# A change to a kernel

A Trainium2 kernel in raw Bass. Each change is traced through the code before it is run; then its result is given, and at the end why.

## The inputs

From the reference program:

~~~python
D_MODEL = 1024
BATCH = 1
SEQ = 512
DEPTH = 1
GRID_W = 64
CTX_LEN = 256
D_MIX = D_MODEL
SSD_WIDTH = D_MIX // 2
SSD_HEADDIM = 64
SSD_HEADS = SSD_WIDTH // SSD_HEADDIM
SSD_GROUPS = 2
HEADS_PER_GROUP = SSD_HEADS // SSD_GROUPS
SSD_STATE = 128
SSD_CONV = 3
SSD_CHUNK = 128
XBC_WIDTH = SSD_WIDTH + 2 * SSD_GROUPS * SSD_STATE
FNET_WIDTH = D_MIX // 4
FNET_GROUPS = 4
FNET_GDIM = FNET_WIDTH // FNET_GROUPS
POOL_WINDOWS = (2, 4, 8, 16)
POOL_WIDTH = D_MIX // 4
POOL_GDIM = POOL_WIDTH // len(POOL_WINDOWS)
D_FF = 256 * ((8 * D_MODEL // 3 + 255) // 256)
FFN_CONV = 3
OFF_Z = 0
OFF_XBC = OFF_Z + SSD_WIDTH
OFF_DT = OFF_XBC + XBC_WIDTH
OFF_FNET = OFF_DT + 2 * SSD_HEADS
OFF_POOL = OFF_FNET + FNET_WIDTH
N_IN = OFF_POOL + POOL_WIDTH
ALPHA = (2.0 * DEPTH) ** 0.25
BETA = (8.0 * DEPTH) ** -0.25
EPS = 1e-6
DEPTH_2 = 2
PLE_DIM = 256
ATT_HEADS = 8
ATT_KV_HEADS = 2
HEAD_DIM = 64
Q_RANK = 256
IDX_HEADS = 8
IDX_DIM = 64
TOPK_MAX = 256
Q_BLOCK = 128
ML_HEADS = 4
def setup_inputs(seed=0):
    out = dict(first_inputs(seed))
    for name, value in second_inputs(seed + 1).items():
        if name != "x":
            out[name + "_2"] = value
    return out
def setup_inputs(seed=0):
    import zlib
    import numpy as np
    out = dict(_drawn_inputs(seed))
    spreads = {}
    factors = {'ctx': 6.95,
     'c_ctx': 5.055,
     'ssd_conv_b': 7.711,
     'ssd_d': 5.414,
     'ssd_norm_w': 2.976,
     'pool_scale': 4.839,
     'ffn_conv_b': 6.995,
     'g_mix_2': 2.675,
     'g_cq_2': 4.924,
     'g_qn_2': 8.0,
     'g_kn_2': 8.0,
     'g_ik_2': 5.038,
     'conv_b_2': 8.0,
     'i_bias_2': 64.0,
     'g_mh_2': 5.994,
     'g_ple_2': 8.0,
     'b_ple_gate_2': 8.0}
    for name, (base, spread) in spreads.items():
        noise = np.random.default_rng([zlib.crc32(name.encode()), seed]).standard_normal(out[name].shape)
        drawn = base * np.exp(spread * noise) if base else spread * noise
        out[name] = __import__('jax').numpy.asarray(drawn.astype(out[name].dtype))
    for name, factor in factors.items():
        out[name] = (out[name] * factor).astype(out[name].dtype)
    return out
~~~

## The kernel

This version passes the check below. Parts that the changes do not touch are left out, as marked.

~~~python
from contextlib import ExitStack
import numpy as np
import concourse.bass as bass
from concourse import mybir
ALU = mybir.AluOpType
ACT = mybir.ActivationFunctionType
F32 = mybir.dt.float32
I32 = mybir.dt.int32
F32R = mybir.dt.float32r
X = mybir.AxisListType.X
T = 512
TC = 256
# ... lines 13 to 30 left out
    at, n = {}, 0
    for name, w in names:
        at[name] = n
        n += w
    return at, n
def const_arrays():
    at, n = const_layout()
# ... lines 38 to 65 left out
    for g, w in enumerate((2, 4, 8, 16)):
        left = w // 2
        hi = np.minimum(pos + w - left, T)
        lo = np.maximum(pos - left, 0)
# ... lines 70 to 85 left out
    at, n = {}, 0
    for name, w in table:
        at[name] = n
# ... lines 89 to 96 left out
    def then_inc(self, h, n):
        return self
    def wait_ge(self, h, n):
        return self
# ... lines 101 to 108 left out
    def wait_ge(self, sem, value):
        if value > self.past.get(sem[0], 0):
            self.past[sem[0]] = value
            self.eng.wait_ge(sem[1], value)
# ... lines 113 to 115 left out
    def up(self, name, *key, by=1):
        self.n[name] = self.n.get(name, 0) + by
        if key:
            self.place[key] = (name, self.n[name])
        return self.handles[name], by
    def at(self, *key):
        if self.first and key not in self.place:
            return ("", None), 0
        name, value = self.place[key]
        return (name, self.handles[name]), value
# ... lines 126 to 132 left out
        self.taken, self.idle, self.age, self.clock = [0] * 8, [True] * 8, [0] * 8, 0
    def take(self, key):
        b = min((b for b in range(8) if self.idle[b]), key=lambda b: self.age[b])
        self.idle[b] = False
        self.of[key] = (b, self.taken[b])
        self.taken[b] += 1
        return self.aps[b]
    def place(self, key, b, keep=False):
# ... lines 141 to 257 left out
    def add(self, name, src, kt, w, split=True, own=False):
        t = Tile(len(self.tiles), src if type(src) is list else [src], kt, w, split, own)
        t.at, t.name = self.n_split % 2, name
# ... lines 261 to 266 left out
        self.split_at, self.half_at, self.before, self.through = {}, {}, {}, {}
        order, held, done_raw = [], {}, {}
        for n, (key, name, halves, over, ahead, who) in enumerate(self.uses):
# ... lines 270 to 290 left out
        for n, (key, name, halves, over, ahead, who) in enumerate(self.uses):
# ... lines 292 to 311 left out
def build(nc, A, out):
# ... lines 313 to 315 left out
    with ExitStack() as ctx:
# ... lines 317 to 325 left out
        up, at, now = tally.up, tally.at, tally.now
        con, par, rb, mod = sb("con", cn), sb("par", pn), sb("rb", rn), sb("mod", 96)
        fw, pw, posi = sb("fw", 128), sb("pw", 128), sb("posi", 4, I32)
# ... lines 329 to 344 left out
        def pc(name, j, w=1):
            return par[:, pat[name] + j:pat[name] + j + w]
# ... lines 347 to 349 left out
        def ps(key):
            return banks.aps[banks.of[key][0]]
# ... lines 352 to 354 left out
        def full(key):
            return handles[f"full{banks.of[key][0]}"], 1
        def free(key):
            return handles[f"free{banks.of[key][0]}"], 1
        def done(key):
            b, n = banks.of[key]
            return (f"full{b}", handles[f"full{b}"]), n + 1
        def taken(key):
            b, n = banks.of[key]
            return (f"free{b}", handles[f"free{b}"]), n + 1
# ... lines 365 to 374 left out
        early = {i: early_t[:, n * SLOT:n * SLOT + SLOT].rearrange("p (k n) -> p k n", k=8) for n, i in enumerate((0, 1, 4, 5, 2, 6, 7))}
        with ExitStack() as low:
# ... lines 377 to 383 left out
            sq1, rs1, rs2, part1 = [cut(512) for _ in range(4)], cut(512), small[:, 0:256], cut(512)
# ... lines 385 to 440 left out
        for l in range(2):
# ... lines 442 to 453 left out
            with ExitStack() as low:
                cut = Cut(sb(f"arena_f{l}", 3072, where=low), 3072)
                n.sq2, n.rs2, n.part = [cut(512) for _ in range(4)], cut(512), cut(512)
# ... lines 457 to 459 left out
                with ExitStack() as high:
                    cut = Cut(sb(f"arena_p{l}", 5120, where=high), 5120)
                    n.pw = cut(4096).rearrange("p (j t) -> p j t", j=8)
                    n.gates = cut(1024).rearrange("p (j t) -> p j t", j=2)
            n.U = [[a[:, v * 4096:(v + 1) * 4096].rearrange("p (j t) -> p j t", j=8) for v in range(2)] for a in (a0, a1)]
# ... lines 465 to 496 left out
        W = Weights()
        w_in, w_up, w_dn = A["w_in"][0], A["ffn_w_up"][0], A["ffn_w_down"][0]
        def cols_of(name, w, o, n):
            for i in n:
                W.add((*name, i), w[:, o + i * 256:o + i * 256 + 256], 8, 256)
        def ada_w(n):
            for i in n:
                W.add(("ada", i), A["w_ada"][0, :, i * 256:i * 256 + 256], 8, 256, split=False)
        def down_w(name, w, k0, kt):
            for i in range(4):
                W.add((*name, i), w[k0 * 128:(k0 + kt) * 128, i * 256:i * 256 + 256], kt, 256)
        ada_w(range(3, 4))
        W.add(("xbc", 2), w_in[:, 1024:1280], 8, 256, own=True)
        for what, i in MIXER_TILES:
            if what == "ada":
                ada_w(range(i, i + 1))
            elif what == "dft":
                W.add((what, i), A["dftl"][i], 4, 512, split=False)
            else:
                src, o = {"xbc": (w_in, 512), "fp": (w_in, 1552), "z": (w_in, 0), "wout": (A["w_out"][0], 0)}[what]
                W.add((what, i), src[:, o + i * 256:o + i * 256 + 256], 8, 256, own=True)
        cols_of(("wout",), A["w_out"][0], 0, range(2, 4))
        for kind, g in (("u", 0), ("u", 1), ("d", 0), ("u", 2), ("d", 1), ("d", 2)):
            if kind == "u":
                for jp in range(GR[g] // 2):
                    o = (sum(GR[:g]) // 2 + jp) * 256
                    W.add(("ug", g, jp), w_up[:, FF1 + o:FF1 + o + 256], 8, 256)
                    W.add(("uv", g, jp), w_up[:, o:o + 256], 8, 256)
            else:
                down_w(("dn", g), w_dn, sum(GR[:g]), GR[g])
        for l in range(2):
            w2 = A["w_in_2"][l]
            cols_of(("tok", l), w2, 0, range(1))
            for what, i in LAYER_TILES:
                if (what, i) == ("tok", 2):
                    W.add((what, l, i), [w2[:, 512:584], w2[:, 2632:2640]], 8, 80, own=True)
                else:
                    src, o = {"tok": (w2, 0), "mqk": (w2, 584), "mv": (w2, 1608), "mo": (w2, 2120), "wo": (A["w_out_2"][l], 0)}[what]
                    W.add((what, l, i), src[:, o + i * 256:o + i * 256 + 256], 8, 256, own=True)
# ... lines 536 to 541 left out
            W.add(("ple", l), [A["w_ple_2"][l][:, q * 256:q * 256 + 256] for q in range(4)], 8, 256)
            cols_of(("pg", l), A["w_ple_gate_2"][l], 0, range(4))
        for t in W.tiles:
# ... lines 545 to 547 left out
            t.hi, t.lo = [x[:, o:o + t.kt * 256].rearrange("p (k n) -> p k n", k=t.kt) for x in (wh_t, wl_t)]
        mixer, layer = [{x: list(pieces(t)) for x, t in tab.items()} for tab in (MIXER, LAYER)]
        FF_ORDER = (("ff1", 0), ("ff1", 1), ("ff2", 0), ("ff1", 2), ("ff2", 1), ("ff1", 3), ("ff2", 2), ("ff2", 3))
        CONV_AT = {u: i % 4 for i, u in enumerate(CONVS)}
        CONV_BEFORE = {u: CONVS[i - 4] if i >= 4 else None for i, u in enumerate(CONVS)}
        SCAN = (((0, 1, 2, 3, 4), (0, 1, 2, 3)), ((1, 0, 5, 4, 3), (3, 2, 1, 0)))
        ATT = [(c, p) for c in (0, 3, 2, 1) for p in range(4)]
        ATT_AT = {u: q % 2 for q, u in enumerate(ATT)}
        ATT_BEFORE = {u: ATT[q - 2] if q >= 2 else None for q, u in enumerate(ATT)}
        CHUNK_BEFORE = {0: None, 3: None, 2: 0, 1: 3}
        ROWS_AT = {j: (2 * (q % 2), 2 * (q % 2) + 1) for q, j in enumerate(LAYER_ROWS)}
        ROWS_BEFORE = {j: LAYER_ROWS[q - 2] if q >= 2 else None for q, j in enumerate(LAYER_ROWS)}
        ADA_ORDER = (0, 2, 1, 3)
        ADA_AT = {i: n % 2 for n, i in enumerate((*ADA_ORDER, *range(4, 12)))}
# ... lines 562 to 577 left out
        def restart():
            tally.n = {}
            banks.restart()
            W.restart()
        def plan():
            tensor(Seat(Counted()), Counted())
            W.plan()
# ... lines 585 to 597 left out
        def sync(e, d):
            d.dma_start(con[:, :], A["consts"]).then_inc(*up("con", "con", by=16))
            d.dma_start(h_t[:, 2048:4096], A["x"][:, 4:8, :].rearrange("p j t -> p (j t)")).then_inc(*up("x1", "x1", by=16))
            d.dma_start(par[:, :], A["params"]).then_inc(*up("par", "par", by=16))
            def ahead(i):
                v = A["w_ada"][0, :, i * 256:i * 256 + 256].rearrange("(k p) n -> p k n", p=128)
                d.dma_start(early[i], v).then_inc(*up(f"ada{i}", "early", i, by=16))
            def load(s):
                if s.i >= NSLOT:
                    b = W.tiles[s.i - NSLOT]
                    if b.split:
                        e.wait_ge(*at("lo", b.name, 0))
                        if b.w > 128:
                            e.wait_ge(*at("lo", b.name, 1))
# ... lines 612 to 614 left out
                for q, src in enumerate(s.srcs):
                    w = src.shape[1]
                    to = s.ap[:, 2 * q:2 * q + 2, :] if s.name[0] == "ple" else s.ap[:, :, o:o + w]
                    d.dma_start(to, src.rearrange("(k p) n -> p k n", p=128)).then_inc(*up(f"slot{s.i % NSLOT}", "load", s.name, by=16))
# ... lines 619 to 621 left out
            load(W.named["xbc", 2])
# ... lines 623 to 625 left out
            load(W.named["ada", 3])
            d.dma_start(dtraw, w_in[:, 1536:1552].rearrange("(k p) n -> p k n", p=128)).then_inc(*up("dtw", "dtw", by=16))
            ahead(6)
            ahead(7)
            d.dma_start(rb[:, :], A["rows"]).then_inc(*up("row", "row", by=16))
            d.dma_start(fw3, A["fnet_w"]).then_inc(*up("fw", "fw", by=16))
            d.dma_start(pw3, A["pool_w"]).then_inc(*up("pw", "pw", by=16))
            d.dma_start(posi[:, :], A["positions"]).then_inc(*up("pos", "pos", by=16))
            e.wait_ge(*done(("var", "c")))
            d.dma_start(con1, A["consts1"]).then_inc(*up("con1", "con1", by=16))
            for s in W.tiles[2:]:
                load(s)
                if s.name[0] == "tok" and s.name[2] == 1:
                    l = s.name[1]
# ... lines 640 to 648 stand in the diff
                b = banks.take(key) if where is None else banks.place(key, where, keep)
                e.wait_ge(*vacant(key))
                if not keep and where is None:
                    banks.drop(key)
                return b
            def use(key, name, halves, over=True, ahead=3, who="vec"):
                W.uses.append((key, name, halves, over, ahead, who))
            def product(key, name, hf, x2, n=T, xk=None, m=128, ks=None, over=True, who="vec", keep=False, ahead=3, step=None,
                        where=None):
                s = W.named[name]
                a, ks = 128 * hf, list(ks or range(s.kt))
                if step != 1:
                    use(key, name, (hf,), over, ahead, who)
                    take(key, keep, where)
                    e.wait_ge(*at("lo", name, hf))
                b = ps(key)
                for k in ks if step is None else ks[4 * step:4 * step + 4]:
                    if xk is not None:
                        e.wait_ge(*at(*xk, k))
                    t.matmul(b[0:m, 0:n], s.hi[:, k, a:a + m], x2[0][:, k, :], start=k == ks[0], stop=False)
                    t.matmul(b[0:m, 0:n], s.hi[:, k, a:a + m], x2[1][:, k, :], start=False, stop=False)
# ... lines 670 to 675 stand in the diff
                    use(key, name, (hf,))
                else:
                    use(key, name, (hf,), True, 0)
                    take(key, keep, where)
                    e.wait_ge(*at("lo", name, hf))
                b, a = ps(key), 128 * hf
                for k in ks[4 * second:4 * second + 4]:
                    if xk is not None:
                        e.wait_ge(*at(*xk, k))
                    t.matmul(b[:, :], s.hi[:, k, a:a + 128], x2[0][:, k, :], start=k == ks[0], stop=False)
                    t.matmul(b[:, :], s.hi[:, k, a:a + 128], x2[1][:, k, :], start=False, stop=False)
                    i = t.matmul(b[:, :], s.lo[:, k, a:a + 128], x2[0][:, k, :], start=False, stop=k == ks[7])
                if second:
                    i.then_inc(*full(key))
            def product_t(key, name, c, xk=None, over=False, ahead=3, where=None):
                s = W.named[name]
                halves = (0, 1) if s.w > 128 else (0,)
                use(key, name, halves, over, ahead)
                b = take(key, where=where)
                for hf in halves:
                    e.wait_ge(*at("lo", name, hf))
                x0, x1 = [x[:, :, c * 128:c * 128 + 128] for x in (xh, xl)]
                for k in range(8):
# ... lines 699 to 701 left out
                    t.matmul(b[:, 0:s.w], x0[:, k, :], s.lo[:, k, 0:s.w], start=False, stop=False)
                    i = t.matmul(b[:, 0:s.w], x1[:, k, :], s.hi[:, k, 0:s.w], start=False, stop=k == 7)
                i.then_inc(*full(key))
            def turn(key, pieces, wait=None, w=128, where=None):
# ... lines 706 to 708 left out
                for n, src in enumerate(pieces):
# ... lines 710 to 712 left out
            def ada(i, half, where=None):
# ... lines 714 to 720 left out
                else:
                    s = W.named["ada", 2 * i + half]
                    src = s.ap
                    use(key, s.name, (), ahead=0)
# ... lines 725 to 757 left out
            def square(tag, j, b, sq, n=T):
# ... lines 759 to 761 left out
                if j < 7:
                    i.then_inc(*up("read", "sqread", tag, j))
# ... lines 764 to 781 left out
            for kind, k, where in mixer["tensor"]:
# ... lines 783 to 809 left out
                elif kind == "dec":
                    b = take(key, where=where[0])
                    e.wait_ge(*at("dta"))
                    for i, m in enumerate((ule, uge, cc("ugt"), cc("ult"), ones)):
# ... lines 814 to 830 left out
                elif kind == "token":
                    s, = k
                    name = ("dft", s)
                    use(key, name, (), ahead=0)
# ... lines 835 to 838 left out
                    for i in range(2):
                        for c in range(4):
                            e.wait_ge(*taken(("feat", c)))
                            j = t.matmul(ps(("token", i))[:, :], fA[:, c, i, s, :], W.named[name].ap[:, c, :],
# ... lines 843 to 853 left out
                elif kind == "groups":
# ... lines 855 to 857 left out
                    if i == 6:
                        e.wait_ge(*at("pw"))
# ... lines 860 to 939 left out
            def sums(tag, rows):
                b = ps(("parts", tag))
                for j in rows:
                    o = 32 * (j % 2)
                    e.wait_ge(*at("W", tag))
# ... lines 945 to 948 left out
                    i.then_inc(*(up("read", "sqread", tag, j) if j < 7 else full(("parts", tag))))
# ... lines 950 to 978 left out
            def up1(g):
                if g == 0:
                    first = [(kind, 0, jl) for jl in range(2) for kind in ("ug", "uv")]
                    for key in first:
                        use(key, (key[0], 0, 0), (key[2],), who="vec" if key == first[0] else "pool")
                        take(key, keep=True)
                    spin(ps(first[0]), 4)
                    for k in range(8):
                        e.wait_ge(*at("xl", "f", k))
                        for key in first:
                            s, c = W.named[key[0], 0, 0], slice(128 * key[2], 128 * key[2] + 128)
                            e.wait_ge(*at("lo", s.name, key[2]))
                            t.matmul(ps(key)[:, :], s.hi[:, k, c], xh[:, k, :], start=k == 0, stop=False)
                            t.matmul(ps(key)[:, :], s.hi[:, k, c], xl[:, k, :], start=False, stop=False)
                            i = t.matmul(ps(key)[:, :], s.lo[:, k, c], xh[:, k, :], start=False, stop=k == 7)
# ... lines 994 to 1015 left out
            def first_rows(l, rows):
                s = W.named["tok", l, 0]
                first = [("tok", l, 0, c) for c in range(4)]
                if rows[0] == 0:
                    for c, key in enumerate(first):
                        use(key, s.name, (0, 1), c == 3, 0)
# ... lines 1022 to 1024 left out
                    for hf in range(2):
                        e.wait_ge(*at("lo", s.name, hf))
                for i in rows:
                    e.wait_ge(*at("xl", f"g{l}", i))
                    for c, key in enumerate(first):
                        x0, x1 = [x[:, i, c * 128:c * 128 + 128] for x in (xh, xl)]
                        t.matmul(ps(key)[:, 0:256], x0, s.hi[:, i, :], start=i == 0, stop=False)
                        t.matmul(ps(key)[:, 0:256], x0, s.lo[:, i, :], start=False, stop=False)
# ... lines 1033 to 1036 left out
            for l in range(2):
                n = layers[l]
                layer_mixer(e, t, l, part, product, product_t, turn, take, spread, first_rows)
                for j in range(8):
                    if j < 4:
                        part(("wo", l, j), ("wo", l, j // 2), j % 2, n.U[0], 1, xk=("u2", l, "m"))
                        banks.drop(("wo", l, j))
                    else:
                        product(("wo", l, j), ("wo", l, j // 2), j % 2, n.U[0])
# ... lines 1046 to 1061 left out
                def down2(g):
                    for j in range(8):
                        product(("ff2", l, g, j), ("ff2", l, g, j // 2), j % 2, n.U[g % 2], xk=("u2", l, g), who="pool")
# ... lines 1065 to 1078 left out
                banks.drop(("parts", ("p", l)))
                s = W.named["ple", l]
                for j in PLE_ROWS:
                    key, q, c = ("pw", l, j), j // 2, slice(128 * (j % 2), 128 * (j % 2) + 128)
                    use(key, s.name, (j % 2,))
                    b = take(key)
                    e.wait_ge(*at("lo", s.name, j % 2))
                    e.wait_ge(*at("pTl", l))
                    for k in range(2):
                        t.matmul(b[:, :], s.hi[:, 2 * q + k, c], xh[:, k, :], start=k == 0, stop=False)
                        t.matmul(b[:, :], s.hi[:, 2 * q + k, c], xl[:, k, :], start=False, stop=False)
                        i = t.matmul(b[:, :], s.lo[:, 2 * q + k, c], xh[:, k, :], start=False, stop=k == 1)
                    i.then_inc(*full(key))
# ... lines 1092 to 1097 stand in the diff
                        for i in range(4):
                            square("g1", i, b, n.sq2)
                    if l == 0 and j == 6:
                        use(("pg", l, j), ("pg", l, 3), (1,), False)
                        first_rows(1, range(3))
                if l == 0:
                    for i, rows in ((4, (3,)), (5, (4, 5)), (6, (6,)), (7, (7,))):
                        square("g1", i, b, n.sq2)
                        first_rows(1, rows)
                    banks.drop(("parts", "g1"))
        def layer_mixer(e, t, l, part, product, product_t, turn, take, spread, first_rows):
            n = layers[l]
            for kind, k, where in layer["tensor"]:
# ... lines 1111 to 1184 left out
                elif kind == "pv":
# ... lines 1186 to 1197 left out
                    if p < 3:
                        j.then_inc(*up("read", "PTread", l, c, p))
# ... lines 1200 to 1207 left out
                elif kind == "gT":
                    e.wait_ge(*at("gate", l))
                    for i, src in enumerate((n.gi, n.g[2])):
# ... lines 1211 to 1233 left out
                elif kind == "num":
# ... lines 1235 to 1243 left out
                    for i, hh in enumerate(two):
# ... lines 1245 to 1248 left out
                    for i, hh in enumerate(two):
# ... lines 1250 to 1252 left out
                    if j < 3:
                        d.then_inc(*up("read", "Dread", l, P, j))
# ... lines 1255 to 1269 left out
                elif kind == "wo":
                    j, = k
                    part(key, ("wo", l, j // 2), j % 2, n.U[0], 0, where[0], xk=("u2", l, "m"), keep=True)
        def scalar(e, a):
            def high(key):
                for name, hf in W.split_at.get(key, ()):
                    high_half(name, hf)
            def high_half(name, hf):
                s, b = W.named[name], W.before[name, hf]
                e.wait_ge(*at("load", name))
                if b is not None:
                    e.wait_ge(*done(W.through[b][0]))
                c = W.columns(name, hf)
# ... lines 1283 to 1312 left out
            def statistics(tag):
                rows_of(("parts", tag), partf, scale=1.0 / 1024)
                e.wait_ge(*at("var1", tag))
                a.activation(roots[:, 0:4], st[:, :, 2], ACT.Sqrt, bias=eps[:, 0:1]).then_inc(*up("act", "root1", tag))
                rows_of(("dl", tag), rsf)
                e.wait_ge(*at("var2", tag))
                a.activation(roots[:, 4:8], var_f, ACT.Sqrt, bias=eps[:, 0:1]).then_inc(*up("act", "root2", tag))
            def root(tag, rs, n=T):
                e.wait_ge(*done(("var", tag)))
                a.activation(rs[:, 0:n], ps(("var", tag))[:, 0:n], ACT.Sqrt, bias=eps[:, 0:1], scale=1.0 / 1024).then_inc(*free(("var", tag)))
            def center(tag, j):
                return at("center", tag, j) if j < 7 else taken(("mean", tag))
            def shifted(tag, src, hi, bias):
                for j in range(8):
                    e.wait_ge(*at("scaled", tag, j))
                    a.activation(hi[:, j, :], src[:, j, :], ACT.Identity, bias=bias(j)).then_inc(*up("act", "xh", tag, j))
            def feed(tag, j, wait, g, sq, into, busy, mine=True):
# ... lines 1330 to 1333 left out
                a.activation(into[:, j, :], h[:, j, :], ACT.Copy, scale=pc(g[0], 8 * g[1] + j)).then_inc(*up("act", "xh", tag, j))
            a.dma_start(h_t[:, 0:2048], A["x"][:, 0:4, :].rearrange("p j t -> p (j t)")).then_inc(*up("x", "x", by=16))
            a.dma_start(hc, A["ctx"]).then_inc(*up("cx", "cx", by=16))
            e.wait_ge(*at("eps"))
            e.wait_ge(*at("par"))
            a.activation(csil[:, :, 0], pc("c", 0, 8), ACT.Silu).then_inc(*up("act", "csil"))
            a.activation(csil[:, :, 1], pc("c_ctx", 0, 8), ACT.Silu).then_inc(*up("act", "csil"))
# ... lines 1341 to 1352 left out
            root("c", rs2, TC)
            def modulated(tag, js, src, hi, w):
                e.wait_ge(*at("mod", 2 + js[0] // 4))
                e.wait_ge(*taken(("adaT", js[0] // 4)))
                for j in js:
                    if j % 2 == 0:
                        e.wait_ge(*at("normed", tag, j))
                        a.activation(src[:, j, :], src[:, j, :], ACT.Identity, bias=mod3[:, j, w:w + 1],
# ... lines 1361 to 1373 left out
            for kind, k, where in mixer["scalar"]:
# ... lines 1375 to 1377 left out
                elif kind == "xa":
# ... lines 1379 to 1383 left out
                    a.activation(acc[CONV_AT[j, w]][:, 0:n], ps(key)[:, 0:n], ACT.Identity, bias=pc("ssd_conv_b", j),
                                 scale=pc("ssd_conv_w", 8 + j)).then_inc(*up("act", "xa", j, w))
# ... lines 1386 to 1425 left out
                elif kind == "go":
# ... lines 1427 to 1430 left out
                    else:
                        out_of(key, mix[:, 6 + s, :], scale=pc("pool_scale", s))
# ... lines 1433 to 1437 left out
                elif kind == "sq":
# ... lines 1439 to 1445 left out
                    a.activation(ssq[:, 8 + 2 * c:10 + 2 * c], ssq[:, 2 * c:2 * c + 2], ACT.Sqrt, bias=eps[:, 0:1],
# ... lines 1447 to 1471 left out
            for j in range(8):
                e.wait_ge(*(at("scaled", "f", j) if j < 7 else taken(("R2", "p1"))))
                a.activation(xh[:, j, :], mix[:, j, :], ACT.Identity, bias=mod3[:, 24 + j, 0:1]).then_inc(*up("act", "xh", "f", j))
                a.activation(h[:, j, :], h[:, j, :], ACT.Identity, bias=ab[:, j:j + 1], scale=ALPHA).then_inc(*up("act", "h1", j))
            high(("uv", 0, 0))
            def up1(g):
                late = None
                for jl in range(GR[g]):
                    for i, kind in enumerate(("ug", "uv")):
# ... lines 1481 to 1491 left out
                        a.activation(tap[n % 8], ps(key)[:, :], ACT.Identity, bias=pc("ffn_conv_b", col),
                                     scale=pc("ffn_conv_w", 4 * 44 + col)).then_inc(*up("act", "tap", n))
# ... lines 1494 to 1516 left out
            for i, dst in enumerate((sinT, cosT)):
# ... lines 1518 to 1524 left out
            for j in range(8):
                e.wait_ge(*(at("scaled", "p2", j) if j < 7 else taken(("R1", "p2"))))
                a.activation(h[:, j, :], h[:, j, :], ACT.Identity, bias=pc("ln2_b", j)).then_inc(*up("act", "hn", "p2", j))
                feed("g0", j, at("hn", "p2", j), ("g_mix_2", 0), sqf, xh, done(("uv", 2, 5)), mine=False)
            for l in range(2):
                n = layers[l]
                e.wait_ge(*taken(("dn", 2, 7)) if l == 0 else at("h3", 0, 7))
                if l:
                    e.wait_ge(*done(("pg", 0, 7)))
# ... lines 1534 to 1540 left out
                def up2(g):
                    for jl in range(8):
                        if g or jl != 1:
                            high(("ff1", l, g, jl))
                        if g == 0 and jl == 0:
                            rows_of(("parts", ("m", l)), n.part)
                            high(("ff1", l, 0, 1))
                            root(("m", l), n.rs2)
# ... lines 1549 to 1553 left out
                        a.activation(n.U[g % 2][0][:, jl, :], n.uu[jl % 4], ACT.Square).then_inc(*up("act", "u2h", l, g, jl))
                def down2(g):
                    for j in range(8):
                        high(("ff2", l, g, j))
                        if g == 3:
                            feed(("p", l), j, taken(("ff2", l, 3, j)), ("g_ple_2", l), n.sq2, n.U[0][0], done(("ff2", l, 2, 7)))
# ... lines 1560 to 1562 left out
                a.dma_start(n.pT, A["p_2"][l]).then_inc(*up("ple", "ple", l, by=16))
# ... lines 1564 to 1567 left out
                up2(3)
                down2(2)
                e.wait_ge(*at("ple", l))
                e.wait_ge(*done(("ff1", l, 3, 7)))
                for k in range(2):
                    a.activation(xh[:, k, :], n.pT[:, k, :], ACT.Copy).then_inc(*up("act", "pTh", l, k))
                down2(3)
                rows_of(("parts", ("p", l)), n.part)
                for m, j in enumerate(PLE_ROWS):
                    high(("pw", l, j))
                    if m % 2 == 0:
                        out_of(("pw", l, j), n.pw[:, j, :])
                    if m == 0:
# ... lines 1581 to 1586 stand in the diff
                    if j < 7:
                        high(("pg", l, j + 1))
                    if (l, j) == (0, 7):
                        a.activation(roots[:, 0:1], eps[:, 0:1], ACT.Sqrt).then_inc(*up("act"))
                    if l == 0:
                        feed("g1", j, at("h3", 0, j), ("g_mix_2", 1), n.sq2, xh, done(("ff1", 0, 3, 7)))
                if l == 0:
                    rows_of(("parts", "g1"), n.part)
        def layer_scalar(e, a, l, high_half, out_of):
            n = layers[l]
            for kind, k, where in layer["scalar"]:
                key = (kind, l, *k)
                if kind == "hi":
                    high_half((k[0], l, k[1]), k[2])
                elif kind == "root":
                    if l:
                        out_of(("var", "g1"), n.st8[:, 120:124], ps(("var", "g1"))[:, 0:8].rearrange("p (c w) -> p c w", w=2)[:, :, 0],
                               ACT.Sqrt, bias=eps[:, 0:1], scale=1.0 / 1024)
# ... lines 1605 to 1622 left out
                elif kind == "cqroot":
                    e.wait_ge(*at("cqsum", l))
                    a.activation(n.st8[:, 0:4], n.st8[:, 0:4], ACT.Sqrt, bias=eps[:, 0:1], scale=1.0 / 256).then_inc(*up("act", "cqroot", l))
# ... lines 1626 to 1637 left out
                elif kind == "ikroot":
                    e.wait_ge(*at("iksum", l))
                    a.activation(n.st8[:, 40:44], n.st8[:, 40:44], ACT.Sqrt, bias=eps[:, 0:1], scale=1.0 / 64).then_inc(*up("act", "ikroot", l))
# ... lines 1641 to 1645 left out
                elif kind == "qroot":
                    e.wait_ge(*at("qsum", l))
                    a.activation(n.st8[:, 0:32], n.st8[:, 0:32], ACT.Sqrt, bias=eps[:, 0:1], scale=1.0 / 64).then_inc(*up("act", "qroot", l))
                elif kind == "kroot":
                    e.wait_ge(*at("ksum", l))
                    a.activation(n.st8[:, 32:40], n.st8[:, 32:40], ACT.Sqrt, bias=eps[:, 0:1], scale=1.0 / 64).then_inc(*up("act", "kroot", l))
# ... lines 1652 to 1678 left out
                elif kind == "exp":
                    c, p = k
                    for i in range(2):
# ... lines 1682 to 1686 left out
                        a.activation(x, x, ACT.Exp, bias=n.st8[:, 80 + m:81 + m], scale=-1.0,
# ... lines 1688 to 1708 left out
                elif kind == "mqb":
# ... lines 1710 to 1714 left out
                    a.activation(x, u, ACT.Identity, bias=pc("conv_b_2", 8 * l + j),
                                 scale=pc("conv_w_2", 32 * l + 24 + j)).then_inc(*up("act", "mqb", l, j))
# ... lines 1717 to 1735 left out
                elif kind == "mosg":
                    j, = k
                    e.wait_ge(*taken(("mo", l, j)))
                    a.activation(n.mo[:, j, :], n.mo[:, j, :], ACT.Sigmoid).then_inc(*up("act", "mosg", l, j))
# ... lines 1740 to 1754 left out
                elif kind == "ho":
                    hh, = k
                    out_of(("num", l, hh), n.mk[:, hh, :], scale=pc("g_mh_2", 4 * l + hh))
# ... lines 1758 to 1761 left out
                elif kind == "er1":
                    e.wait_ge(*taken(("nnT", l)))
                    a.activation(n.er, n.er, ACT.Sqrt, bias=eps[:, 2:3]).then_inc(*up("act", "er1", l))
                elif kind == "u2h":
# ... lines 1766 to 1770 left out
                    a.activation(n.U[0][0][:, j, :], src, ACT.Copy).then_inc(*up("act", "u2h", l, "m", j))
        def vector(e, v):
            def low(key):
                for name, hf in W.split_at.get(key, ()):
                    if W.half_at[name, hf] == "vec":
                        low_half(name, hf)
            def low_half(name, hf):
                s, c = W.named[name], W.columns(name, hf)
                e.wait_ge(*at("hi", name, hf))
                v.tensor_tensor(s.lo[:, :, c], s.ap[:, :, c], s.hi[:, :, c].bitcast(F32),
                                ALU.subtract).then_inc(*up("lo_vec", "lo", name, hf))
            def after():
                e.wait_ge(*now("vec"))
            def modulation(i):
                e.wait_ge(*done(("adaT", i)))
                out = mod3[:, 4 * i:4 * i + 4, :]
                v.tensor_tensor(out, ps(("adaT", i))[:, 0:8].rearrange("p (j w) -> p j w", w=2),
                                pc("b_ada", 4 * i, 4).unsqueeze(2).to_broadcast([128, 4, 2]), ALU.add).then_inc(*free(("adaT", i)))
                if i // 2 in (1, 4):
                    e.wait_ge(*taken(("adaT", i)))
                    v.tensor_scalar(out, out, 1.0, None, ALU.add).then_inc(*up("vec", "mod", i))
# ... lines 1792 to 1801 left out
            def gains(tag, g, b, step, centered):
                G, B = pc(g, 0, 8), pc(b, 0, 8)
                if step == 0:
                    v.tensor_copy(gq[:, 0, :], B).then_inc(*up("vec"))
                    v.tensor_copy(gq[:, 1, :], G).then_inc(*up("vec"))
                    v.tensor_tensor(gq[:, 2, :], G, G, ALU.mult).then_inc(*up("vec", "gain", tag, 0))
                    v.memset(wt[:, 0:512], 0.0).then_inc(*up("vec"))
                    v.tensor_scalar(ab, B, ALPHA, None, ALU.mult).then_inc(*up("vec"))
# ... lines 1810 to 1812 left out
                    v.tensor_copy(W2[:, :, 3], gq[:, 2, :]).then_inc(*up("vec"))
# ... lines 1814 to 1818 left out
                        v.tensor_scalar(b1, B, gk[:, 0:1], None, ALU.subtract).then_inc(*up("vec"))
                    else:
                        v.tensor_copy(b1, B).then_inc(*up("vec"))
                    after()
                    v.tensor_tensor(gq2[:, 1, :], b1, b1, ALU.mult).then_inc(*up("vec"))
                    v.tensor_tensor(gq2[:, 0, :], G, b1, ALU.mult).then_inc(*up("vec", "gain", tag, 1))
                    v.tensor_scalar(W1[:, :, 1], gq[:, 2, :], 2.0, gk[:, 2:3], ALU.mult, ALU.subtract).then_inc(*up("vec"))
                    if centered:
                        v.tensor_scalar(W1[:, :, 4], G, gk[:, 1:2], None, ALU.subtract).then_inc(*up("vec"))
                else:
# ... lines 1829 to 1831 left out
                    v.tensor_scalar(W1[:, :, 5], gq2[:, 0, :], gk[:, 3:4], None, ALU.subtract).then_inc(*up("vec", "W", tag))
# ... lines 1833 to 1845 left out
                v.tensor_tensor(prod, st[:, :, 0:2], st[:, :, 0:1].to_broadcast([128, 4, 2]), ALU.mult).then_inc(*up("vec", "st", tag))
                after()
                v.tensor_tensor(st[:, :, 2:4], st[:, :, 2:4], prod, ALU.subtract).then_inc(*up("vec", "var1", tag))
# ... lines 1849 to 1851 left out
                v.tensor_tensor(st[:, :, 3:6], st[:, :, 3:6], inv1.unsqueeze(2).to_broadcast([128, 4, 3]), ALU.mult).then_inc(*up("vec", "m2", tag))
                after()
                v.tensor_tensor(var_f, st[:, :, 3], inv1, ALU.mult).then_inc(*up("vec"))
                if centered:
                    v.tensor_tensor(square_f, st[:, :, 4], st[:, :, 4], ALU.mult).then_inc(*up("vec"))
                after()
                v.scalar_tensor_tensor(var_f, st[:, :, 5], 2.0, var_f, ALU.mult, ALU.add).then_inc(*up("vec"))
                after()
                if centered:
                    v.tensor_tensor(var_f, var_f, square_f, ALU.subtract).then_inc(*up("vec"))
                    after()
                v.tensor_scalar(var_f, var_f, gk[:, 4:5], 0.0, ALU.add, ALU.max).then_inc(*up("vec", "var2", tag))
# ... lines 1864 to 1868 left out
            def modulated(tag, src, hi, lo, rs, n, g, bias):
                e.wait_ge(*at("rs", tag))
                for j in range(9):
                    if j < 8:
                        v.scalar_tensor_tensor(src[:, j, :], src[:, j, :], g(j), rs[:, 0:n], ALU.mult, ALU.mult).then_inc(*up("vec", "scaled", tag, j))
                    if j:
                        e.wait_ge(*at("xh", tag, j - 1))
                        v.scalar_tensor_tensor(lo[:, j - 1, :], src[:, j - 1, :], bias(j - 1), hi[:, j - 1, :].bitcast(F32), ALU.add,
                            ALU.subtract).then_inc(*up("vec", "xl", tag, j - 1))
            def feed(tag, j, g, hi, lo):
                e.wait_ge(*at("xh", tag, j))
                v.scalar_tensor_tensor(lo[:, j, :], h[:, j, :], pc(g[0], 8 * g[1] + j), hi[:, j, :].bitcast(F32), ALU.mult,
                    ALU.subtract).then_inc(*up("vec", "xl", tag, j))
            def soft_a(dst, raw, e1, sign, name):
                v.tensor_scalar(e1, raw, -1.0, None, ALU.mult).then_inc(*up("vec"))
                after()
                v.tensor_tensor(e1, e1, raw, ALU.min).then_inc(*up("vec"))
                v.tensor_scalar(dst, raw, sign, 0.0, ALU.mult, ALU.max).then_inc(*up("vec", *name))
            def soft_c(dst, raw, e1, e2):
                v.tensor_tensor(dst, dst, e2, ALU.add).then_inc(*up("vec"))
                after()
                v.tensor_scalar(e2, e1, 1.0, None, ALU.add).then_inc(*up("vec"))
                after()
                v.tensor_scalar(raw, e2, 1.0, None, ALU.subtract).then_inc(*up("vec"))
                after()
                v.tensor_tensor(e1, e1, raw, ALU.subtract).then_inc(*up("vec"))
                v.reciprocal(e2, e2).then_inc(*up("vec"))
                after()
                v.tensor_tensor(e1, e1, e2, ALU.mult).then_inc(*up("vec"))
                after()
                v.tensor_tensor(dst, dst, e1, ALU.add).then_inc(*up("vec"))
# ... lines 1900 to 1911 left out
                    v.tensor_tensor(src[:, j, :], src[:, j, :], rs[:, 0:n], ALU.mult).then_inc(*up("vec", "normed", tag, j))
            def modulated_part(tag, js, src, hi, lo, w):
# ... lines 1914 to 1918 left out
                for j in js:
                    e.wait_ge(*at("xh", tag, j))
                    v.tensor_tensor(lo[:, j, :], src[:, j, :], hi[:, j, :].bitcast(F32), ALU.subtract).then_inc(*up("vec", "xl", tag, j))
# ... lines 1922 to 1939 left out
            v.tensor_copy(dts[:, :, 0:16], dtraw).then_inc(*up("vec", "dtwide"))
# ... lines 1941 to 1952 left out
            for kind, k, where in mixer["vector"]:
# ... lines 1954 to 1956 left out
                elif kind == "xt":
# ... lines 1958 to 1960 left out
                    v.scalar_tensor_tensor(x[:, 1:n], u[:, 0:n - 1], pc("ssd_conv_w", j), x[:, 1:n], ALU.mult, ALU.add).then_inc(*up("vec"))
# ... lines 1962 to 1984 left out
                    v.tensor_scalar(dtb, dta, 1.0, None, ALU.add).then_inc(*up("vec", "dtL"))
# ... lines 1986 to 1989 left out
                    v.tensor_scalar(aneg, aneg, -1.0, None, ALU.mult).then_inc(*up("vec"))
# ... lines 1991 to 1996 left out
                    v.tensor_tensor(w3[:, :, 0:8], dt3[:, :, 0:8], ex4[:, 2, :, 0:8], ALU.mult).then_inc(*up("vec"))
                    v.tensor_tensor(w3[:, :, 8:16], dt3[:, :, 8:16], ex4[:, 3, :, 8:16], ALU.mult).then_inc(*up("vec", "w3"))
# ... lines 1999 to 2012 left out
                    v.tensor_tensor(P1[:, :, 1:544], P0[:, :, 0:543], P0[:, :, 1:544], ALU.add).then_inc(*up("vec"))
                    after()
                    v.tensor_tensor(P2[:, :, 2:543], P1[:, :, 1:542], P1[:, :, 3:544], ALU.add).then_inc(*up("vec"))
# ... lines 2016 to 2018 left out
                    v.tensor_tensor(po[0][0:64, :], P1[0:64, 0, 16:528], iv[0:64, 0, :], ALU.mult).then_inc(*up("vec"))
                    v.tensor_tensor(po[0][64:128, :], P2[64:128, 0, 16:528], iv[64:128, 0, :], ALU.mult).then_inc(*up("vec"))
                    v.tensor_tensor(P1[:, 1, 4:541], P2[:, 1, 2:539], P2[:, 1, 6:543], ALU.add).then_inc(*up("vec"))
                    after()
                    v.tensor_tensor(po[1][0:64, :], P1[0:64, 1, 16:528], iv[0:64, 1, :], ALU.mult).then_inc(*up("vec"))
                elif key == ("pool", 2):
                    after()
                    v.tensor_tensor(P2[:, 1, 16:528], P1[:, 1, 12:524], P1[:, 1, 20:532], ALU.add).then_inc(*up("vec"))
# ... lines 2027 to 2122 left out
                elif kind == "mo":
# ... lines 2124 to 2127 left out
                    v.tensor_tensor(mix[:, 0:4, c * 128:c * 128 + 128], ps(("mixT", c))[:, :].rearrange("p (j t) -> p j t", j=4),
                       pc("ssd_norm_w", 0, 4).unsqueeze(2).to_broadcast([128, 4, 128]), ALU.mult).then_inc(*free(("mixT", c)))
# ... lines 2130 to 2150 left out
            for j in range(9):
                if j < 8:
                    e.wait_ge(*at("centered", "p1", j))
                    i = v.scalar_tensor_tensor(h[:, j, :], mix[:, j, :], pc("ln1_g", j), ps(("R1", "p1"))[:, :], ALU.mult, ALU.mult)
# ... lines 2155 to 2174 left out
            def rope_tables():
# ... lines 2176 to 2180 left out
                for i, (shift, add) in enumerate(((0.0, 0.0), (0.25, float(np.pi / 2)))):
# ... lines 2182 to 2200 left out
            def up1(g):
                for jl in range(GR[g]):
# ... lines 2203 to 2206 left out
                    for m, (dr, dc) in enumerate(TAPS):
                        w = (dr + 1) * 3 + dc + 1
                        for i, kind in enumerate(("ug", "uv")):
# ... lines 2210 to 2212 left out
                            k = v.scalar_tensor_tensor(o, grid(ps(key)[:, :], dr, dc, True), pc("ffn_conv_w", w * 44 + col), o, ALU.mult, ALU.add)
# ... lines 2214 to 2239 left out
            for j in range(10):
                if j < 8:
                    e.wait_ge(*at("centered", "p2", j))
                    i = v.scalar_tensor_tensor(h[:, j, :], mix[:, j, :], pc("ln2_g", j), ps(("R1", "p2"))[:, :], ALU.mult, ALU.mult)
# ... lines 2244 to 2246 left out
            for l in range(2):
# ... lines 2248 to 2254 left out
                def up2(g):
                    for jl in range(8):
# ... lines 2257 to 2259 left out
                        if g == 0 and jl == 0:
                            low(("ff1", l, 0, 1))
                            inverse(("m", l), n.rs2)
                            e.wait_ge(*at("rs", ("m", l)))
                        e.wait_ge(*done(key))
                        v.scalar_tensor_tensor(u, ps(key)[:, :], 0.0, n.rs2, ALU.max, ALU.mult).then_inc(*free(key))
# ... lines 2266 to 2268 left out
                        v.tensor_tensor(n.U[g % 2][1][:, jl, :], u, n.U[g % 2][0][:, jl, :].bitcast(F32), ALU.subtract).then_inc(*up("vec", "u2", l, g, jl))
                def down2(g):
                    for j in range(8):
# ... lines 2272 to 2276 left out
                        if g == 3:
                            feed(("p", l), j, ("g_ple_2", l), *n.U[0])
# ... lines 2279 to 2284 left out
                down2(2)
                for k in range(2):
                    e.wait_ge(*at("pTh", l, k))
                    v.tensor_tensor(xl[:, k, :], n.pT[:, k, :], xh[:, k, :].bitcast(F32), ALU.subtract).then_inc(*up("vec", "pTl", l))
                down2(3)
                for m, j in enumerate(PLE_ROWS):
                    low(("pw", l, j))
                    if m % 2:
                        e.wait_ge(*done(("pw", l, j)))
                        v.tensor_copy(n.pw[:, j, :], ps(("pw", l, j))[:, :]).then_inc(*free(("pw", l, j)))
                    if m == 3:
                        inverse(("p", l), n.rs2)
                low(("pg", l, 0))
# ... lines 2298 to 2303 stand in the diff
                    e.wait_ge(*taken(("pw", l, j)))
                    v.tensor_tensor(g, g, n.pw[:, j, :], ALU.mult).then_inc(*up("vec"))
                    after()
                    v.tensor_tensor(h[:, j, :], h[:, j, :], g, ALU.add).then_inc(*up("vec", "h3", l, j))
                    if j < 7:
                        low(("pg", l, j + 1))
                    if l == 0:
                        feed("g1", j, ("g_mix_2", 1), xh, xl)
        def layer_vector(e, v, l, low_half, after, inverse, soft_a, soft_c):
            n = layers[l]
            def rope_on(src, nh, *name):
                co, si = [x.rearrange("p (c f) -> p c f", c=4).unsqueeze(2).to_broadcast([128, 4, nh, 8]) for x in (cosT, sinT)]
                x1, x2 = src[:, :, :, 0:8], src[:, :, :, 8:16]
# ... lines 2317 to 2319 left out
                v.tensor_tensor(r4[1], x2, si, ALU.mult).then_inc(*up("vec"))
                v.tensor_tensor(r4[2], x2, co, ALU.mult).then_inc(*up("vec"))
# ... lines 2322 to 2324 left out
                v.tensor_tensor(x2, r4[2], r4[3], ALU.add).then_inc(*up("vec", *name))
            for kind, k, where in layer["vector"]:
                key = (kind, l, *k)
                if kind == "lo":
# ... lines 2329 to 2364 left out
                elif kind == "ctT":
                    i, = k
                    e.wait_ge(*done(("cqT", l, i)))
                    v.tensor_scalar(n.ctT[:, i, :], ps(("cqT", l, i))[:, :], pc("g_cq_2", 2 * l + i), None,
# ... lines 2369 to 2486 left out
                elif kind == "mqc":
# ... lines 2488 to 2490 left out
                    for sh in (3, 2, 1):
                        if sh < 3:
                            after()
                        i = v.scalar_tensor_tensor(x[:, sh:512], u[:, 0:512 - sh], pc("conv_w_2", 32 * l + (3 - sh) * 8 + j), x[:, sh:512], ALU.mult, ALU.add)
# ... lines 2495 to 2566 left out
                elif kind == "u2":
# ... lines 2568 to 2570 left out
                    v.tensor_tensor(n.U[0][1][:, j, :], src, n.U[0][0][:, j, :].bitcast(F32), ALU.subtract).then_inc(*up("vec", "u2", l, "m", j))
        def gpsimd(e, p):
            def low(key):
                for name, hf in W.split_at.get(key, ()):
                    if W.half_at[name, hf] == "pool":
                        low_half(name, hf)
            def low_half(name, hf):
                s, c = W.named[name], W.columns(name, hf)
                e.wait_ge(*at("hi", name, hf))
                for k in range(0, s.kt, 2):
                    i = p.tensor_tensor(s.lo[:, k:k + 2, c], s.ap[:, k:k + 2, c], s.hi[:, k:k + 2, c].bitcast(F32), ALU.subtract)
                i.then_inc(*up("lo_pool", "lo", name, hf))
# ... lines 2583 to 2586 left out
            for kind, k, where in mixer["gpsimd"]:
                if kind == "lo":
# ... lines 2589 to 2710 left out
~~~

## The check

Each version is built for the chip and then run in the instruction-level simulator with its race detector on. The run must end, and the outputs must be finite and agree with the reference within bounds. A version can fail by a data race, a semaphore race, a deadlock, NaN or inf, wrong values, a read of memory that it has not written, or a refusal by the build. The simulator fills memory that was never written with NaN and refuses most reads of bytes that still belong to an earlier tile. The race detector takes semaphore waits and drains, with what follows from them, as order. Queue order serves between TensorE's matmuls and transposes, except in the row-tile case below; on another engine it does not order a compute instruction's write after an earlier compute instruction's read, whatever the distance. It also counts as data races, when nothing orders them, two engines on one PSUM bank and 32-partition quadrant, reads included; two matmuls from different row tiles of one tiling mode into one bank and quadrant; and two Pool instructions in which different Q7 cores both read or both write the same 16 partitions, the cores being counted from each operand's start partition. A wait on an engine's compute instruction covers its earlier compute instructions. Most reads of SBUF or PSUM bytes last written under another tensor's name are refused, padding included.

## Change 1, to the kernel above

~~~diff
--- before.py
+++ after.py
@@ -640,9 +640,12 @@
                     e.wait_ge(*(at("h3", 0, 7) if l else at("centered", "p2", 7)))
                     for i, w in enumerate(("w_iq_up_2", "w_q_up_2")):
                         d.dma_start(layers[l].wq[:, i], A[w][l].rearrange("(k p) n -> p k n", p=128)).then_inc(*up("wq", "wq", l, by=16))
-            for j in range(8):
+            for j in range(7):
                 e.wait_ge(*at("h3", 1, j))
                 d.dma_start(out[j * 128:j * 128 + 128, :], h[:, j, :]).then_inc(*up("out", "out", by=16))
+            for q, c in enumerate((slice(0, 256), slice(256, 512))):
+                e.wait_ge(*at("h3half", q))
+                d.dma_start(out[896:1024, c], h[:, 7, c]).then_inc(*up("out", "out", by=16))
             e.wait_ge(*at("out"))
         def tensor(e, t):
             def take(key, keep=False, where=None):
@@ -670,6 +673,17 @@
                     i = t.matmul(b[0:m, 0:n], s.lo[:, k, a:a + m], x2[0][:, k, :], start=False, stop=k == ks[-1])
                 if step != 0:
                     i.then_inc(*full(key))
+            def last_row(key, name, x2):
+                s = W.named[name]
+                use(key, name, (1,))
+                b = take(key)
+                e.wait_ge(*at("lo", name, 1))
+                for c in (slice(0, 256), slice(256, 512)):
+                    for k in range(8):
+                        t.matmul(b[:, c], s.hi[:, k, 128:256], x2[0][:, k, c], start=k == 0, stop=False)
+                        t.matmul(b[:, c], s.hi[:, k, 128:256], x2[1][:, k, c], start=False, stop=False)
+                        i = t.matmul(b[:, c], s.lo[:, k, 128:256], x2[0][:, k, c], start=False, stop=k == 7)
+                    i.then_inc(*(full(key) if c.start else up("read", "lasthalf")))
             def part(key, name, hf, x2, second, where=None, xk=None, keep=False, ks=range(8)):
                 s = W.named[name]
                 if second:
@@ -1092,6 +1106,9 @@
                     if j == 0:
                         fold(("var", ("p", l)), ("parts", ("p", l)), n.part)
                 for j in range(8):
+                    if (l, j) == (1, 7):
+                        last_row(("pg", l, j), ("pg", l, 3), n.U[0])
+                        continue
                     product(("pg", l, j), ("pg", l, j // 2), j % 2, n.U[0], xk=("xl", ("p", l)), where=SPARE[j % 3] if l == 0 else None)
                     if l == 0 and j == 4:
                         b = take(("parts", "g1"), keep=True, where=SPARE[3])
@@ -1581,6 +1598,12 @@
                         root(("p", l), n.rs2)
                 high(("pg", l, 0))
                 for j in range(8):
+                    if (l, j) == (1, 7):
+                        for q, c in enumerate((slice(0, 256), slice(256, 512))):
+                            e.wait_ge(*(taken(("pg", l, j)) if q else at("lasthalf2")))
+                            a.activation(n.gates[:, j % 2, c], n.gates[:, j % 2, c], ACT.Sigmoid,
+                                         bias=pc("b_ple_gate_2", 8 * l + j)).then_inc(*up("act", "gatehalf", q))
+                        continue
                     e.wait_ge(*taken(("pg", l, j)))
                     a.activation(n.gates[:, j % 2, :], n.gates[:, j % 2, :], ACT.Sigmoid,
                                  bias=pc("b_ple_gate_2", 8 * l + j)).then_inc(*up("act", "gate", l, j))
@@ -2298,6 +2321,17 @@
                 e.wait_ge(*at("rs", ("p", l)))
                 for j in range(8):
                     g = n.gates[:, j % 2, :]
+                    if (l, j) == (1, 7):
+                        for q, c in enumerate((slice(0, 256), slice(256, 512))):
+                            e.wait_ge(*(done(("pg", l, j)) if q else at("lasthalf")))
+                            v.tensor_tensor(g[:, c], ps(("pg", l, j))[:, c], n.rs2[:, c], ALU.mult).then_inc(
+                                *(free(("pg", l, j)) if q else up("vec", "lasthalf2")))
+                            e.wait_ge(*at("gatehalf", q))
+                            e.wait_ge(*taken(("pw", l, j)))
+                            v.tensor_tensor(g[:, c], g[:, c], n.pw[:, j, c], ALU.mult).then_inc(*up("vec"))
+                            after()
+                            v.tensor_tensor(h[:, j, c], h[:, j, c], g[:, c], ALU.add).then_inc(*up("vec", "h3half", q))
+                        continue
                     e.wait_ge(*done(("pg", l, j)))
                     v.tensor_tensor(g, ps(("pg", l, j))[:, :], n.rs2, ALU.mult).then_inc(*free(("pg", l, j)))
                     e.wait_ge(*at("gate", l, j))
~~~

### Trace

1. Hunks in order.
 - `sync`: the store loop runs `range(7)`. Two DMAs of `h[:, 7, c]` into `out[896:1024, c]` follow, waiting on `h3half` 0 and 1.
 - `tensor`: new `last_row`. One bank from `take(key)`, columns 0:256 then 256:512, with increments `read`/`lasthalf` and `full(key)`.
 - `tensor` loop: for (l, j) = (1, 7), `last_row` replaces `product`.
 - `scalar`: for (1, 7), two half sigmoids on `n.gates[:, 1, c]`, waiting on `lasthalf2` and then `taken`, raising `gatehalf`.
 - `vector`: for (1, 7), two half passes of multiply, multiply and add, raising `lasthalf2`, `free` and `h3half`.

2. Stores. The loop issues j = 0..6, which is 7 DMAs, and the new loop issues 2. `up("out", "out", by=16)` makes the place of `out` 9·16 = 144, and `e.wait_ge(*at("out"))` asks for that whole total, so all nine must land. The slices cover rows 896 to 1023 and columns 0:256 and 256:512, so the output is complete. Could the q = 0 DMA read `h[:, 7, 0:256]` while VectorE writes it? It waits on `at("h3half", 0)`, raised by the add that wrote those columns. The q = 1 add writes other bytes, `h[:, 7, 256:512]`. Closed.

3. `last_row` operands. `s.hi[:, k, 128:256]` is the j % 2 = 1 half of `("pg", 1, 3)`, matching `hf` = 1 and `a = 128 * hf` in `product`. `use(key, name, (1,))` has the defaults of `use`, `over=True, ahead=3, who="vec"`, which are also the defaults `product` passes. The accumulator slice is 256 fp32 columns, within one bank.

4. Is the lost `xk=("xl", ("p", l))` wait a gap? `product` for (1, 0) waits `at(*xk, k)` for k = 0..7 on the same TensorE queue, and the j = 7 call reads the same `n.U[0]`. The wait on `lo` half 1 remains. Those earlier waits close this.

5. Does the second `start=k == 0` damage the first half? The Trainium skill's PSUM page says `first_mm` clears the written-bits of the whole 2 KiB bank in the quadrants written, but not the data. At c = 256:512, k = 0, the bits of columns 0:256 go clear. No later matmul of this group writes columns 0:256, so nothing there is overwritten or added wrongly. Within columns 256:512, the first matmul overwrites and the 23 that follow add. The values stand.

6. Semaphore counts. First trip, c.start = 0: after 24 matmuls, `up("read", "lasthalf")` raises `read` by 1. Second trip, c.start = 256: `full(key)` raises `full{b}` by 1. `done(key)` expects n + 1, met by that one increment. VectorE raises `free{b}` once, at q = 1, so `taken` is met once. `lasthalf2` is an ordinary count on `vec`. Each count is consistent.

7. Does anything circle? VectorE q = 0 waits on `lasthalf` (TensorE), multiplies, and raises `lasthalf2`. ScalarE q = 0 waits on that and raises `gatehalf` 0. VectorE continues to its q = 1 wait, `done`, which TensorE raises without waiting on VectorE. ScalarE q = 1 waits on `taken`, raised by VectorE's q = 1 multiply, which comes before VectorE's wait on `gatehalf` 1. There is no cycle.

8. Now the PSUM bank between the halves. TensorE's stream in `last_row` has no wait between the trips: the last matmul of columns 0:256 carries `lasthalf`, and the next instruction is `t.matmul(b[:, c], ...)` with c = 256:512, k = 0, into the same `b`. What holds VectorE back from that bank meanwhile? Its q = 0 read is `v.tensor_tensor(g[:, c], ps(("pg", l, j))[:, c], n.rs2[:, c], ALU.mult)`, and the wait before it is only `at("lasthalf")`. `ps(key)` is `banks.aps[banks.of[key][0]]`, the very bank `take(key)` returned.

9. Trace that overlap. `lasthalf` is met when the 24th matmul completes. Matmuls 25 to 48 remain, all writing partitions 0..127 of that bank. VectorE's q = 0 read covers partitions 0..127, columns 0:256. The quadrants are all four on both sides. `lasthalf` orders the read after matmul 24 only. Matmuls 25 to 48 have no wait on VectorE. `done` comes after the read in VectorE's queue, so it cannot order that read after matmul 48.

10. Do disjoint columns excuse it? The PSUM page says a different address in the same bank and quadrant still collides, that TensorE writing against VectorE reading raises `PSUM_COLLISION`, and that semaphores should guard by bank and quadrant rather than address. The check also counts two engines on one PSUM bank and quadrant as a data race, reads included. The suspicion therefore holds: the read and matmuls 25 to 48 are unordered on one bank.

11. The base form shows the contrast in printed code: `e.wait_ge(*done(("pg", l, j)))` precedes `v.tensor_tensor(g, ps(("pg", l, j))[:, :], ...)`, and `done` follows the last matmul of the bank. The new q = 0 path is the one that reads earlier.

12. Remaining places. ScalarE q = 0 rewrites `n.gates[:, 1, 0:256]` in SBUF after `lasthalf2`, and VectorE q = 0 reads it after `gatehalf` 0. VectorE q = 1 writes columns 256:512, which ScalarE q = 0 never touches. The `g` product and the add have `after()` between them, and `taken(("pw", l, j))` still guards `n.pw`. VectorE's q = 1 bank read follows `done`, so no matmul of the group is left by then. Operands are legal: one PSUM input on VectorE, and SBUF halves of 256 columns at aligned offsets.

13. Names. `gate` and `h3` for (1, 7) are no longer placed. In the printed lines they are consumed at (1, 7) only by the VectorE path and the sync loop, and both were replaced. Some of the surrounding lines are left out and are not judged.

14. Weighing. Stores, counts, written-bits and waits hold. One fault stands: VectorE reads columns 0:256 of the bank while TensorE, with no wait, fills columns 256:512 of that bank in the same quadrants. No semaphore orders them on any schedule, so the race detector should report it whatever the timing, and values would not be what fails first. The forecast is a data race on a PSUM bank.

Verdict before the run: it fails with a data race (chance of passing: 4 in 100).

### Result

The version failed with a data race.

~~~text
PsumBankConflict: PSUM bank conflict (core 0): DVE READ(ps4) and the earlier PE WRITE(ps4) both use PSUM bank 4, partitions 0-31, and nothing orders them: the earlier instruction is PE instruction #9187 and engine DVE is only synchronized with PE instructions through #9168.
Prior Instruction I-11208 :  PE Matmult out=[dt.float32@ps4_set+256:[[512, 128], [1, 256]]] in=[dt.float32r@acts10_set+3328:[[8192, 128], [1, 256]], dt.float32r@wh_set+3712:[[4096, 128], [1, 128]]] start_tensor_calc=False stop_tensor_calc=False tile_size=(128, 128) tile_position=(0, 0) 
Current Instruction I-17604 : DVE TensorTensor wait:S[read]>=100 out=[dt.float32@arena_p1_set+4608:[[5120, 128], [1, 256]]] in=[dt.float32@ps4_set:[[512, 128], [1, 256]], dt.float32@arena_f1_set+2048:[[3072, 128], [1, 256]]] op=AluOpType.mult  update:S[vec]++1
~~~

## Trying a fix

Step 9 found it: `lasthalf`, the printed `S[read]>=100`, reaches PE #9168, while #9187 writes `ps4_set+256` in the second trip, k = 6. Giving each half its own bank through `take` separates read and writes; waiting for `done` would undo the halves.

~~~diff
--- before.py
+++ after.py
@@ -677,12 +677,13 @@
                 s = W.named[name]
                 use(key, name, (1,))
-                b = take(key)
                 e.wait_ge(*at("lo", name, 1))
                 for c in (slice(0, 256), slice(256, 512)):
+                    half = key if c.start else (*key, 0)
+                    b = take(half)
                     for k in range(8):
                         t.matmul(b[:, c], s.hi[:, k, 128:256], x2[0][:, k, c], start=k == 0, stop=False)
                         t.matmul(b[:, c], s.hi[:, k, 128:256], x2[1][:, k, c], start=False, stop=False)
                         i = t.matmul(b[:, c], s.lo[:, k, 128:256], x2[0][:, k, c], start=False, stop=k == 7)
-                    i.then_inc(*(full(key) if c.start else up("read", "lasthalf")))
+                    i.then_inc(*full(half))
             def part(key, name, hf, x2, second, where=None, xk=None, keep=False, ks=range(8)):
                 s = W.named[name]
@@ -1601,5 +1602,5 @@
                     if (l, j) == (1, 7):
                         for q, c in enumerate((slice(0, 256), slice(256, 512))):
-                            e.wait_ge(*(taken(("pg", l, j)) if q else at("lasthalf2")))
+                            e.wait_ge(*taken(("pg", l, j) if q else ("pg", l, j, 0)))
                             a.activation(n.gates[:, j % 2, c], n.gates[:, j % 2, c], ACT.Sigmoid,
                                          bias=pc("b_ple_gate_2", 8 * l + j)).then_inc(*up("act", "gatehalf", q))
@@ -2324,7 +2325,7 @@
                     if (l, j) == (1, 7):
                         for q, c in enumerate((slice(0, 256), slice(256, 512))):
-                            e.wait_ge(*(done(("pg", l, j)) if q else at("lasthalf")))
-                            v.tensor_tensor(g[:, c], ps(("pg", l, j))[:, c], n.rs2[:, c], ALU.mult).then_inc(
-                                *(free(("pg", l, j)) if q else up("vec", "lasthalf2")))
+                            half = ("pg", l, j) if q else ("pg", l, j, 0)
+                            e.wait_ge(*done(half))
+                            v.tensor_tensor(g[:, c], ps(half)[:, c], n.rs2[:, c], ALU.mult).then_inc(*free(half))
                             e.wait_ge(*at("gatehalf", q))
                             e.wait_ge(*taken(("pw", l, j)))
~~~

Each half now has one take, one `full` and one `free`, so VectorE reads a finished bank while TensorE writes another. If allocation returned the same bank, the second take would wait for the first half's `free`, which needs nothing from the second half. The extra take shifts only the last bank choice. Weight planning still sees one use, under the later key. The main remaining risk is a left-out rule about banks or keys. Chance of passing: 88 in 100.

The patched version passed the check.

The pass bears out the cause and shows no second fault. The patch cures: each half has its own take, `full` and `free`, so where the two takes return different banks, VectorE's first read can still overlap the second half's matmuls. The cost is a second bank for this product. That the banks differ rests on the left-out `banks.drop` and its effect on `idle` and `age`, and the pass alone does not show it. The forecast's wait of the second `take` on the first `free`, should the bank be the same, rests on left-out `vacant`. The patched version was not run on a chip.

## Why change 1 failed

The deciding rule is the stated check, which counts two engines on one bank and quadrant as a race, and the Trainium skill's PSUM page, by which disjoint columns still collide. Before the change, `done(("pg", l, j))` came after the bank's last matmul. A chip would likely be harmed too (not run): the PSUM page reports `PSUM_COLLISION` and wrong data in colliding reads.

The trace in hindsight. The forecast was right, and by the true cause, found in steps 8 to 10. Step 13 leaves left-out lines unjudged. The patched version keeps the split stores, the half adds and the missing `xk` wait, and it met no fault in the simulator, which supports steps 2, 4, 12 and 13 there. Step 5's point about cleared bits was tested by neither run: the failing one stopped at the conflict, and in the patched version the second half has its own take, so its first matmul clears bits either in another bank or, by the forecast's wait, in one whose first half has been read.

To carry over. When a change lets an engine read part of a PSUM bank early, check whether TensorE still has unordered writes to any column of that bank in the same quadrants; while such writes remain, a wait on the matmul that filled the columns read is not enough.
